# A change to a kernel

A Trainium2 kernel in raw Bass. Each change is traced through the code before it is run; then its result is given, and at the end why.

## The inputs

From the reference program:

~~~python
D_MODEL = 1024
BATCH = 1
SEQ = 256
DEPTH = 2
CHUNK = 64
Q_BLOCK = 128
HEAD_DIM = 64
N_HEADS_TOTAL = D_MODEL // HEAD_DIM
N_HEADS_B = N_HEADS_TOTAL // 4
N_HEADS_A = (N_HEADS_TOTAL - N_HEADS_B) // 2
N_HEADS_C = N_HEADS_TOTAL - N_HEADS_A - N_HEADS_B
DIFF_QK_DIM = HEAD_DIM // 2
DIFF_V_DIM = HEAD_DIM
WIDTH_A = N_HEADS_A * HEAD_DIM
WIDTH_B = N_HEADS_B * DIFF_V_DIM
WIDTH_C = N_HEADS_C * HEAD_DIM
B_QK_WIDTH = N_HEADS_B * 2 * DIFF_QK_DIM
D_MIX = WIDTH_A + WIDTH_B + WIDTH_C
IN_COLS = 3 * WIDTH_A + 2 * B_QK_WIDTH + WIDTH_B + 3 * WIDTH_C
LEFT_CHUNKS = 8
BAND = (LEFT_CHUNKS + 1) * CHUNK
REL_CLIP = 128
D_FF = 2816
NORM_EPS = 1e-6
NEG_INF = -1e30
FFN_RESIDUAL_WEIGHT = 0.5
MEM_LEN = 256
NSA_HEADS = 8
NSA_GROUPS = 2
NSA_HEAD_DIM = 64
CMP_BLOCK = 32
CMP_STRIDE = 16
CMP_HIDDEN = 4 * NSA_HEAD_DIM
SEL_BLOCK = 64
N_SEL = 16
WINDOW = 512
NSA_QBLOCK = 64
FORCE_SCORE = 1e4
GLA_HEADS = 4
GLA_HEAD_DK = 64
GLA_HEAD_DV = 128
GLA_RANK = 16
GLA_TAU = 16.0
def setup_inputs(seed=0):
    out = dict(first_inputs(seed))
    for name, value in second_inputs(seed + 1).items():
        if name != "x":
            out[name + "_2"] = value
    return out
def setup_inputs(seed=0):
    import zlib
    import numpy as np
    out = dict(_drawn_inputs(seed))
    spreads = {}
    factors = {'diff_lambda_q1': 3.687,
     'diff_lambda_k1': 8.0,
     'mem_2': 2.956,
     'ln_mix_2': 8.0,
     'b_merge_2': 8.0,
     'nsa_q_norm_2': 8.0,
     'nsa_k_norm_2': 8.0,
     'cmp_pe_2': 30.772,
     'gla_b_gate_2': 8.0,
     'gla_norm_2': 8.0,
     'mem_norm_2': 8.0,
     'mem_w_kv_2': 2.824,
     'mem_q_norm_2': 8.0,
     'mem_k_norm_2': 8.0,
     'ln_mlp_2': 5.934}
    for name, (base, spread) in spreads.items():
        noise = np.random.default_rng([zlib.crc32(name.encode()), seed]).standard_normal(out[name].shape)
        drawn = base * np.exp(spread * noise) if base else spread * noise
        out[name] = jnp.asarray(drawn.astype(out[name].dtype))
    for name, factor in factors.items():
        out[name] = (out[name] * factor).astype(out[name].dtype)
    return out
~~~

## The kernel

This version passes the check below. Parts that the changes do not touch are left out, as marked.

~~~python
import math
from contextlib import ExitStack
import numpy as np
import concourse.bass as bass
from concourse import mybir
F32 = mybir.dt.float32
F32R = mybir.dt.float32r
I32 = mybir.dt.int32
ALU = mybir.AluOpType
ACT = mybir.ActivationFunctionType
AX = mybir.AxisListType
P = 128
S = 256
MT = S // P
D = 1024
KD = D // P
L = 2
# ... lines 18 to 34 left out
PIECES = L * (PIECES1 + PIECES2)
STREAM = PIECES + RING
assert PIECES1 % RING == 0 and PIECES2 % RING == 0
LEVELS = (128, 64, 32, 16, 8, 4, 2, 1)
class At:
    def __init__(self, sem, value):
        self.sem, self.value = sem, value
class Queue:
    def __init__(self, engine, sem):
        self.engine, self.sem = engine, sem
        self.n, self.seen = 0, {}
    def after(self, *steps):
        for step in steps:
            if isinstance(step, At):
                self.engine.wait_ge(step.sem, step.value)
                continue
            queue, n = step
            if self.seen.get(id(queue), 0) < n:
                self.engine.wait_ge(queue.sem, n)
                self.seen[id(queue)] = n
        return self.engine
    def step(self, instruction):
        instruction.then_inc(self.sem, 1)
        self.n += 1
        return (self, self.n)
    def restart(self):
        self.n, self.seen = 0, {}
def build(nc, T):
    with ExitStack() as stack:
        build_in(nc, T, stack)
def build_in(nc, T, stack):
    def sb(name, shape, dtype=F32):
        return stack.enter_context(nc.sbuf_tensor(name, list(shape), dtype))
    def sem(name):
        return stack.enter_context(nc.semaphore(name))
    pe, dve, act, pool, sp = nc.tensor, nc.vector, nc.scalar, nc.gpsimd, nc.sync
    three = [pe.engine, act.engine, dve.engine]
# ... lines 72 to 80 left out
    memkv = sb("memkv", [P, MT, 1024])
# ... lines 82 to 85 left out
    special = sb("special", [P, 5888])
    extra = sb("extra", [P, 2048])
    small = sb("small", [P, 512])
    psum = stack.enter_context(nc.psum_tensor("psum", [P, 8, 512], F32))
    ident = consts[:, 0:128]
    tri = consts[:, 128:256]
    ones = consts[:, 256:384]
    strict = consts[:, 512:640]
    causal = consts[:, 640:896]
    cmp_table = consts[:, 896:928].rearrange("p (m n) -> p m n", m=MT)
    cmp_valid = consts[:, 928:960].rearrange("p (m n) -> p m n", m=MT)
    own_values = consts[:, 960:968]
    own_keys = consts[0:32, 968:970]
    inv_freq = consts[:, 976:984]
    f32 = lambda a: a.bitcast(F32)
    s_landed = [sem(f"s_landed{i}") for i in range(RING)]
    s_hi = sem("s_hi")
    s_lo = sem("s_lo")
# ... lines 104 to 110 stand in the diff
    s_prod = sem("s_prod")
    s_turn = sem("s_turn")
    s_ahi = sem("s_ahi")
    s_alo = sem("s_alo")
# ... lines 115 to 121 stand in the diff
        for slot in range(RING):
            sp.wait_ge(s_lo, turn * RING + slot + 1)
            sp.dma_start(raw[:, slot, :], T["stream"][(turn + 1) * RING + slot]).then_inc(s_landed[slot], 16)
    with pool.Fori(0, STREAM // RING) as turn:
        for slot in range(RING):
            pool.wait_ge(s_hi, turn * RING + slot + 1)
            pool.tensor_tensor(lo[:, slot, :], raw[:, slot, :], f32(hi[:, slot, :]),
                               ALU.subtract).then_inc(s_lo, 1)
    def round_piece(first, c):
        slot = c % RING
        act.wait_ge(s_landed[slot], first * (16 // RING) + 16 * (c // RING + 1))
        act.activation(hi[:, slot, :], raw[:, slot, :], ACT.Copy).then_inc(s_hi, 1)
    def next_piece(first, c):
        act.wait_ge(s_used, first + c + 1)
# ... lines 136 to 142 left out
    def strip(first, c, a_hi, a_lo, bank, between=None, parts=None):
        for j in range(4):
            slot = next_piece(first, c + j)
            PE.after(*(parts[j:j + 1] if parts else ()))
# ... lines 147 to 180 left out
                after_first(PE.step(last))
                for i in range(1, n_kt):
                    act.wait_ge(s_used, first + c + i + 1)
                    round_piece(first, c + i + AHEAD)
        return At(s_used, first + (c + n_kt + 1))
    def exp_and_ln():
        act.preload_act_table_set("natural_log_exp_and_others")
    def rsqrt(v, t, y, *ready):
        s = AC.step(AC.after(*ready).activation(t, v, ACT.Ln))
        s = AC.step(AC.after(s).activation(y, t, ACT.Exp, scale=-0.5))
        s = VE.step(VE.after(s, *ready).tensor_tensor(t, y, y, ALU.mult))
        s = VE.step(VE.after(s).tensor_tensor(t, t, v, ALU.mult))
        s = VE.step(VE.after(s).tensor_scalar(t, t, -0.5, 1.5, ALU.mult, ALU.add))
        return VE.step(VE.after(s).tensor_tensor(y, y, t, ALU.mult))
# ... lines 195 to 201 stand in the diff
        ss, t, y = cells
        for m in range(MT):
            s = AC.step(AC.after(*ready).activation(scratch[:, m, :], src[:, m, :], ACT.Square,
                                                    accum_out=ss[:, m:m + 1]))
        s = VE.step(VE.after(s).tensor_scalar(ss, ss, 1.0 / D, EPS, ALU.mult, ALU.add))
        return rsqrt(ss, t, y, s)
    def to_features(src, gain, out_hi, out_lo, banks, done):
        parts, turned = [], {}
        for m in range(MT):
            for pair, bank in enumerate(banks):
                pe_ = PE.after(*done[m])
                for i in range(2):
                    k = 2 * pair + i
                    t = pe_.transpose(psum[:, bank, i * S + m * P:i * S + m * P + P], src[:, m, k * P:k * P + P],
                                      ident)
                turned[pair] = PE.step(t) if m else None
        for pair, bank in enumerate(banks):
            kts = [(2 * pair + i, psum[:, bank, i * S:i * S + S]) for i in range(2)]
            for k, part in kts:
                a = AC.step(AC.after(turned[pair]).activation(out_hi[:, k, :], part, ACT.Copy,
                                                              scale=1.0 if gain is None else gain[:, k:k + 1]))
            for k, part in kts:
                b = VE.step(VE.after(a).scalar_tensor_tensor(out_lo[:, k, :], part,
                                                             1.0 if gain is None else gain[:, k:k + 1],
                                                             f32(out_hi[:, k, :]), ALU.mult, ALU.subtract))
            parts.append(b)
        return parts
    def add_norm(gain, bank, m, *ready):
# ... lines 230 to 234 left out
        VE.step(VE.after(s).tensor_scalar(v, ss, 1.0 / D, EPS, ALU.mult, ALU.add))
# ... lines 236 to 238 left out
        return VE.step(VE.after(s).scalar_tensor_tensor(x[:, m, :], work_post[:, m, :], y, x[:, m, :], ALU.mult,
                                                        ALU.add))
    def add_plain(bank, m, *ready):
        f = psum[:, bank + 2 * m:bank + 2 * m + 2, :].rearrange("p a b -> p (a b)")
        return VE.step(VE.after(*ready).tensor_tensor(x[:, m, :], x[:, m, :], f, ALU.add))
    def feed_forward(first, c, strips, gated, strips_before, parts, scale, finish):
# ... lines 245 to 249 left out
        def project(base, c, n, parts=None):
            pe.wait_ge(s_prod, n + 1)
            done = strip(base, c, h_hi, h_lo, 0, parts=parts)
            for q in (act, dve):
                q.wait_ge(done.sem, done.value)
# ... lines 255 to 289 left out
        project(first, c, n0, parts)
# ... lines 291 to 296 left out
        whole = left // per_turn
        if whole:
            with nc.Fori(0, whole, engines=three) as i:
# ... lines 300 to 323 left out
    def pipeline(units):
        states = [None] * len(units)
        def do(part, i):
            if 0 <= i < len(units) and units[i][part]:
                states[i] = units[i][part](i % 2, states[i])
# ... lines 329 to 335 left out
    stat = [[cell(8) for _ in range(6)] for _ in range(2)]
    def softmax_parts(slot, products, ready, tables, segments, row_tiles=False, scales=False):
# ... lines 338 to 345 left out
        for i, ((col, width), table) in enumerate(zip(segments, tables)):
# ... lines 347 to 351 left out
            else:
                a = VE.step(dve.tensor_tensor_reduce(prob[:, w], psum[:, bank, w], table, 1.0, HUGE, ALU.add, ALU.min,
# ... lines 354 to 406 left out
                s = AC.step(AC.after(end, *ready).activation(dst[:, m, :], src, ACT.Copy, scale=y[:, m:m + 1]))
            else:
                s = VE.step(VE.after(end, *ready).tensor_scalar(dst[:, m, :], src, y[:, m:m + 1], None, ALU.mult))
        return s
    def load(target, source, s=None, **how):
        act.dma_start(target, source, **how).then_inc(s or s_par, 16)
        loads[0] += not s
    loads = [0]
    x_cells = (cell(2), cell(2), cell(2))
    scale = x_cells[2]
    f_cells = (cell(2), cell(2), cell(2), cell(2))
    eps = cell(1)
    work_sq = big[:, 2048:4096].rearrange("p (m d) -> p m d", m=MT)
# ... lines 420 to 433 stand in the diff
    def end_layer():
        nc.multi_engine_barrier(three)
        for one in layer_sems:
            act.sem_clear(one)
        start_counts()
        nc.multi_engine_barrier(three)
        for queue in (PE, AC, VE):
            queue.restart()
        for reads in (score_read, prob_read, pt_read):
# ... lines 443 to 458 stand in the diff
    lam_t = special[:, 1280:1312]
    ob = special[:, 1536:2048]
    ob2 = special[:, 2048:2560]
    lb = [special[:, 2560 + 384 * i:2944 + 384 * i] for i in range(2)]
    lams = cell(8)
    c_ratio = [cell(2), cell(2)]
    r0 = cell(8)
# ... lines 466 to 472 stand in the diff
        for i in range(3):
# ... lines 474 to 480 stand in the diff
        for i, weight in enumerate((0.5, 1.0, 0.5)):
            post_ready = VE.step(dve.tensor_scalar(post[i], post[i], weight / -2, None, ALU.mult))
        VE.after(post_ready)
        done = feed_forward(first, 0, FFN_STRIPS, True, 0, parts, scale, lambda m, end: add_norm(post[0], 4, m, end))
        parts = to_features(x, pre1[:, 1, :], h_hi, h_lo, (2, 3, 4, 5), done)
        x_scale = row_scale(x, work_sq, x_cells, *done[1])
        s = VE.step(dve.tensor_scalar(band, band, -1.0, None, ALU.mult))
        band_ready = VE.step(VE.after(s).memset(band[0:64, :, 192:256], BIG))
        for i in range(2):
            s = VE.step(VE.after(s).tensor_tensor_reduce(lam_t, lam_in[:, 2 * i, :], lam_in[:, 2 * i + 1, :], 1.0,
                                                 0.0, ALU.mult, ALU.add, lams[:, i:i + 1]))
        s = AC.step(AC.after(s).activation(lams[:, 2:4], lams[:, 0:2], ACT.Exp))
        s = VE.step(VE.after(s).tensor_tensor(lams[:, 4:5], lams[:, 3:4], lams[:, 2:3], ALU.subtract))
        lam_ready = VE.step(VE.after(s).tensor_tensor(lams[:, 5:6], lams[:, 4:5], lam_c[:, 0:1], ALU.subtract))
        minus_lam = lams[:, 5:6]
        gain_ready = VE.step(dve.tensor_scalar(subln, subln, lam_c[:, 1:2], None, ALU.mult))
        done = {}
        def diff_units():
            units = []
            for h in range(NB):
                for m in range(MT):
                    def score(slot, _, h=h, m=m):
# ... lines 503 to 511 left out
                    def finish(slot, s, h=h, m=m):
# ... lines 513 to 519 left out
                        return VE.step(VE.after(c1).scalar_tensor_tensor(
                            prob[:, 0:keys], prob[:, S:S + keys], c_ratio[slot][:, 0:1], prob[:, 0:keys],
                            ALU.mult, ALU.add))
# ... lines 523 to 537 left out
        def diff():
# ... lines 539 to 550 left out
            s = VE.step(VE.after(s).tensor_reduce(ob_s, q3, AX.X, ALU.add))
            s = VE.step(VE.after(s).tensor_scalar(ob_s, ob_s, 1.0 / 64, EPS, ALU.mult, ALU.add))
# ... lines 553 to 555 left out
            s = VE.step(VE.after(s, gain_ready).tensor_tensor(o3, o3, subln.unsqueeze(1).broadcast_to((P, 8, 64)),
# ... lines 557 to 569 left out
        def head_units(col, kind, ready):
            units = []
            for h in range(6):
# ... lines 573 to 575 left out
                def band_score(slot, _, h=h, q=q, k=k):
# ... lines 577 to 582 left out
                def stick_score(slot, _, q=q, k=k):
# ... lines 584 to 601 left out
                def stick_turn(slot, s):
# ... lines 603 to 609 left out
                    s = VE.step(VE.after(t, *pt_read.get(slot, ())).tensor_tensor(w, lb[slot], psum[:, TURNED, 0:384],
                                                                                  ALU.add))
# ... lines 612 to 649 left out
        for i in range(COLS1 // 512):
            bank = 2 * (i % 2)
            PE.after(*([done[i - 2]] if i > 1 else []))
            end = strip(first, c, h_hi, h_lo, bank, between, None if i else parts)
# ... lines 654 to 665 left out
            while kt not in y_done:
                between()
            PE.after(y_done[kt])
            rows(first, c + i, kt, y_hi, y_lo, 0, i == 0, False)
            between()
        while work:
            between()
        PE.after(*(y_done[kt] for kt in OUT_ORDER[-2:]))
        x_done = []
        end = last_rows(first, c + KD - 2, OUT_ORDER[-2], 2, y_hi, y_lo, 0,
                        lambda end: x_done.append((add_norm(post[1], 0, 0, end),)))
        x_done.append((add_norm(post[1], 0, 1, end),))
        c += KD
        parts = to_features(x, pre1[:, 2, :], h_hi, h_lo, (4, 5, 6, 7), x_done)
# ... lines 680 to 685 stand in the diff
    masks = special[:, 0:1024].rearrange("p (i q) -> p i q", i=8)
    b_merge = special[:, 1024:4096]
    gain12 = special[:, 4096:4864]
    gla_gain = special[:, 4864:4865]
# ... lines 690 to 696 stand in the diff
    znq = big[:, 0:2048].rearrange("p (m c) -> p m c", m=MT)
    z3 = big[:, 2048:2640].rearrange("p (m c) -> p m c", m=MT)
    gqk = big[:, 2640:3664].rearrange("p (m c) -> p m c", m=MT)
    gv = big[:, 3664:4688].rearrange("p (m c) -> p m c", m=MT)
    gr = big[:, 4688:5712].rearrange("p (m c) -> p m c", m=MT)
    mq = big[:, 5712:6736].rearrange("p (m c) -> p m c", m=MT)
    merge = big[:, 6736:12880].rearrange("p (m c) -> p m c", m=MT)
    windows = [[big[:, 6736 + 512 * kv:7248 + 512 * kv]]
               + [w[:, 2 * kv:2 * kv + 2, :].rearrange("p a b -> p (a b)") for w in (y_hi, y_lo)] for kv in range(2)]
    doubled = big[:, 8784:9808]
    decays = merge[:, :, 2 * D:3 * D].rearrange("p m (l t) -> p m l t", l=4)
# ... lines 708 to 714 stand in the diff
    pc = extra[:, 1312:1568]
    pct = extra[:, 1568:1824]
    hid_rows = extra[0:32, 0:512]
# ... lines 718 to 724 stand in the diff
    mn16, sum16, inv16 = cell(16), cell(16), cell(16)
    s24, t24, y24 = cell(24), cell(24), cell(24)
    s8, t8, y8 = cell(8), cell(8), cell(8)
# ... lines 728 to 768 stand in the diff
            s2 = VE.step(VE.after(s).tensor_tensor(tmp, a_, b_, ALU.mult))
        s = VE.step(VE.after(s2).tensor_tensor(x1, tmps[0], tmps[1], ALU.subtract))
        return VE.step(VE.after(s).tensor_tensor(x2, tmps[2], tmps[3], ALU.add))
    def head_norm(flat, groups, width, scratch, cells, gain, *ready):
        v3 = flat.rearrange("p (g d) -> p g d", d=width)
        sq, t_, y_ = (c_[:, 0:groups] for c_ in cells)
        s = AC.step(AC.after(*ready).activation(scratch, flat, ACT.Square))
        s = VE.step(VE.after(s, *ready).tensor_reduce(sq, scratch.rearrange("p (g d) -> p g d", d=width), AX.X, ALU.add))
        s = VE.step(VE.after(s).tensor_scalar(sq, sq, 1.0 / width, EPS, ALU.mult, ALU.add))
        s = rsqrt(sq, t_, y_, s)
        s = VE.step(VE.after(s).tensor_tensor(v3, v3, y_.unsqueeze(2).broadcast_to((P, groups, width)), ALU.mult))
        if gain is None:
# ... lines 781 to 790 stand in the diff
        load(mem_gain, T["mem_gain"][layer])
# ... lines 792 to 807 stand in the diff
            sq8, t_8, y_8 = s8, t8, y8
            for m in range(MT):
                for h in range(4):
                    s = AC.step(AC.after(got["mq"], got["nsa"]).activation(
                        softf[:, P * (4 * m + h):P * (4 * m + h + 1)], mq[:, m, P * h:P * h + P], ACT.Square, accum_out=sq8[:, 4 * m + h:4 * m + h + 1]))
            s = VE.step(VE.after(s).tensor_scalar(sq8, sq8, 1.0 / P, EPS, ALU.mult, ALU.add))
            q_scale = rsqrt(sq8, t_8, y_8, s)
            yield
            for m in range(MT):
                for h in range(4):
                    s = AC.step(AC.after(got["mk"]).activation(
                        softf[:, 1024 + P * (4 * m + h):1024 + P * (4 * m + h + 1)], memkv[:, m, P * h:P * h + P],
                        ACT.Square, accum_out=k8[:, 4 * m + h:4 * m + h + 1]))
            s = VE.step(VE.after(s).tensor_scalar(k8, k8, 1.0 / P, EPS, ALU.mult, ALU.add))
            s = rsqrt(k8, kt8, ky8, s)
            k3 = memkv[:, :, 0:512].rearrange("p m (h d) -> p m h d", h=4)
# ... lines 824 to 829 left out
            s = turn_qk(mq, [(P * h, qT[:, h, :], mem_gain[:, 0:1]) for h in range(4)], (got["mq"], gain_ready))
            yield
            s = turn_qk(memkv, [(P * h, kT[:, h, :], mem_gain[:, 1:2]) for h in range(4)], (k_s,))
# ... lines 833 to 835 left out
            for h in range(4):
                def score(slot, _, h=h, s=s):
# ... lines 838 to 842 left out
                def out(slot, s, h=h):
                    pe_ = PE.after(s, *bank_read[OUT])
                    for k in range(2):
                        t = pe_.matmul(psum[:, OUT, 0:S], memkv[:, k, 512 + P * h:640 + P * h],
# ... lines 847 to 857 left out
        def nsa_prep():
# ... lines 859 to 862 left out
            ready = (s, got["nk"], gain_ready, *idle)
            for m in range(MT):
                a = AC.step(AC.after(*ready).activation(sq[:, m * 768:m * 768 + 768], z4[:, m, :], ACT.Square))
            s = VE.step(VE.after(a, *ready).tensor_reduce(s24, sq.rearrange("p (g d) -> p g d", d=64), AX.X, ALU.add))
            s = VE.step(VE.after(s).tensor_scalar(s24, s24, 1.0 / 64, EPS, ALU.mult, ALU.add))
# ... lines 868 to 873 left out
            for m in range(MT):
                s = VE.step(VE.after(s2).tensor_tensor(z4[:, m, :], z4[:, m, :], gain12, ALU.mult))
            yield
            for m in range(MT):
                q4 = z4[:, m, :].rearrange("p (h d) -> p h d", d=64)
                cos, sin = (trig[:, f, m, :].unsqueeze(1).broadcast_to((P, 12, 8)) for f in range(2))
# ... lines 880 to 896 left out
        def windows_of(kv):
# ... lines 898 to 907 left out
            for g in range(2):
                ps4 = psum[:, bank, g * S:g * S + S].rearrange("p (n j r) -> p r j n", j=8, r=2)
                for par in range(2):
                    for half in range(2):
                        pr = slice(64 * par, 64 * par + 64)
                        src = ps4[pr, par, :, half:half + 15]
                        a = VE.step(VE.after(z_).tensor_tensor(
                            whole[pr, 8 * half:8 * half + 8, g, 0:15], src,
                            pe_rows[pr, kv, 8 * half:8 * half + 8].unsqueeze(2).broadcast_to((64, 8, 15)), ALU.add))
# ... lines 917 to 936 left out
        def hidden():
            h_, a_, b_ = hid
# ... lines 939 to 945 left out
            s = VE.step(VE.after(s).tensor_scalar(a_, a_, 0.044715, 1.0, ALU.mult, ALU.add))
            s = VE.step(VE.after(s).tensor_tensor(a_, a_, h_, ALU.mult))
            s = VE.step(VE.after(s).tensor_scalar(a_, a_, -50.0, None, ALU.max))
            s = AC.step(AC.after(s).activation(a_, a_, ACT.Exp, scale=-2.0 * math.sqrt(2.0 / math.pi)))
            s = VE.step(VE.after(s).tensor_scalar(a_, a_, 1.0, None, ALU.add))
            s = VE.step(VE.after(s).reciprocal(b_, a_))
            got["hid"] = VE.step(VE.after(s).tensor_tensor(h_, h_, b_, ALU.mult))
        def nsa():
            hidden()
            yield
            h4 = hid[0].rearrange("p (k e n) -> p k e n", k=2, e=2)
            pe_ = PE.after(got["hid"], *bank_read[TURNED])
# ... lines 958 to 961 left out
            s = VE.step(VE.after(s).tensor_tensor_reduce(tmp32, kcn, kcn, 1.0, 0.0, ALU.mult, ALU.add, c1_[0:32, :]))
            s = VE.step(VE.after(s).tensor_scalar(c1_[0:32, :], c1_[0:32, :], 1.0 / 64, EPS, ALU.mult, ALU.add))
            s = rsqrt(c1_[0:32, :], c2_[0:32, :], c3_[0:32, :], s)
            s = VE.step(VE.after(s).scalar_tensor_tensor(kcn, kcn, c3_[0:32, 0:1], cmp_gain, ALU.mult, ALU.mult))
            s = rotate(kcn, 1, trig[0:32, 0, 2, :], trig[0:32, 1, 2, :], [tmp32[:, 8 * i:8 * i + 8] for i in range(4)],
# ... lines 967 to 970 left out
            r_ = VE.step(VE.after(got["hid"]).tensor_copy(
# ... lines 972 to 988 left out
            s = VE.step(VE.after(s).tensor_scalar(gates, gates, 1.0, None, ALU.add))
# ... lines 990 to 996 left out
            def cmp_score(slot, _):
# ... lines 998 to 1007 left out
                for m in range(MT):
                    s = VE.step(VE.after(t).tensor_tensor(g3(pc, m), g3(psum[:, bank, :], m), tab(cmp_table, m),
                                                          ALU.add))
# ... lines 1011 to 1018 left out
                s = VE.step(VE.after(s2).tensor_reduce(sum16, all3, AX.X, ALU.add))
# ... lines 1020 to 1037 left out
            for j in range(4):
                for b in range(2):
                    for g in range(2):
                        half = slice(64 * g, 64 * g + 64)
                        def score(slot, _, j=j, b=b, g=g, half=half):
# ... lines 1043 to 1050 left out
                            col = S * (j % 2)
                            if b == 0 and g == 0:
                                PE.after(got["pct"], *bank_read[OUT]).matmul(
                                    psum[:, OUT, col:col + S], vb[:, j * P:j * P + P], pct, start=True, stop=False,
                                    skip_group_check=True)
                            PE.after(s)
                            v = z3[:, :, b * P + 64 * g:b * P + 64 * g + 64]
                            t = PE.step(causal_out(slot, s, 64 * g, v, col, False, True))
                            pt_read[slot] = (t,)
                            if b == 1 and g == 1:
                                s = split_out(psum[:, OUT, col:col + S], y_hi[:, j, :], y_lo[:, j, :], t)
                                bank_read[OUT] = (s,)
                                y_done[0].append(s)
                        units.append((score, finish, lambda slot, s: turn_blocks(slot, s, BLOCKS), None, out))
# ... lines 1065 to 1070 stand in the diff
            for m in range(MT):
                t = pe_.transpose(psum[0:16, TURNED, m * P:m * P + P], z3[:, m, 280:296], ident)
            t = PE.step(t)
            qk = s
            s = VE.step(VE.after(t).tensor_copy(glow, psum[0:16, TURNED, 0:S]))
            bank_read[TURNED] = (s,)
            yield
            pe_ = PE.after(s, *score_read.get(0, ()))
            for i in range(2):
                t = pe_.matmul(psum[:, SCORE[0], i * S:i * S + S], w_gate[:, i * P:i * P + P], glow, start=True,
                               stop=True, skip_group_check=True)
            t = PE.step(t)
            zt, ab, b_sum = qT[:, 2:4, :], kT[:, 2:4, :], softf[:, 0:512].rearrange("p (i t) -> p i t", i=2)
            idle = idle_now()
            for i in range(2):
                s = VE.step(VE.after(t).tensor_scalar(zt[:, i, :], psum[:, SCORE[0], i * S:i * S + S],
                                                      b_gate[:, i:i + 1], None, ALU.add))
# ... lines 1088 to 1092 left out
            for i in range(2):
                s2 = VE.step(VE.after(s, *idle).tensor_tensor_scan(ab[:, i, :], consts[:, 256:512], zt[:, i, :], 0.0,
                                                                   ALU.mult, ALU.add))
# ... lines 1096 to 1098 left out
            q_buf = memkv[:, :, :].rearrange("p m c -> p (m c)").rearrange("p (l t) -> p l t", l=8)
# ... lines 1100 to 1102 left out
            for hp in range(2):
# ... lines 1104 to 1120 left out
                for hh in range(2):
                    for m in range(MT):
                        half_ = slice(64 * hh, 64 * hh + 64)
                        h = 2 * hp + hh
                        def score(slot, _, m=m, half_=half_, h=h, hp=hp, ready=ready):
# ... lines 1126 to 1138 left out
                            s = VE.step(VE.after(t).tensor_tensor(
                                prod.rearrange("p (i q) -> p i q", i=8),
                                psum[:, 4:6, :].rearrange("p a (i q) -> p (a i) q", i=4), masks, ALU.mult))
                            score_read[0] = score_read[1] = (s,)
                            s = VE.step(VE.after(s, *prob_read.get(slot, ())).tensor_reduce(
                                att[slot], prod.rearrange("p (i q) -> p q i", i=8), AX.X, ALU.add))
# ... lines 1145 to 1171 left out
            s = VE.step(VE.after(s).tensor_scalar(s8, s8, 1.0 / P, EPS, ALU.mult, ALU.add))
# ... lines 1173 to 1199 left out
        dests = {"mq": mq, "nq": znq[:, :, 0:512], "nk": znq[:, :, 512:1024], "z3": z3, "gqk": gqk, "gv": gv,
                 "mk": memkv[:, :, 0:512], "mv": memkv[:, :, 512:1024]}
        free = {0: (), 2: ()}
        n_merge = 0
        for i, name in enumerate(names):
# ... lines 1205 to 1218 left out
            else:
                end = strip(first, c, h_hi, h_lo, bank, between, parts if i == 0 else None)
            c += 4
            if name == "merge":
                cols = slice(512 * n_merge, 512 * n_merge + 512)
                for m in range(MT):
                    s = VE.step(VE.after(end, x_scale).scalar_tensor_tensor(
                        merge[:, m, cols], psum[:, bank + m, :], scale[:, m:m + 1], b_merge[:, cols], ALU.mult, ALU.add))
                n_merge += 1
            elif name == "gr":
                for m in range(MT):
                    s = AC.step(AC.after(end, x_scale).activation(gr[:, m, :], psum[:, bank + m, :], ACT.Silu,
                                                                  scale=scale[:, m:m + 1]))
                exp_and_ln()
            elif name in ("mk", "mv"):
                s = take_out(dests[name], bank, end, i % 2, m_cells[2], m_scale, x_scale)
            else:
                s = take_out(dests[name], bank, end, i % 2, scale, x_scale)
# ... lines 1237 to 1246 stand in the diff
                work.append(nsa_prep())
            if name == "mq":
                work.append(mem_attention())
            between()
        for m in range(MT):
            for b in (2, 0, 1):
                w = merge[:, m, b * D:b * D + D]
                gate_done = AC.step(AC.after(s).activation(w, w, ACT.Sigmoid))
        exp_and_ln()
        merge_done = []
        def take_branch(b, m, end):
            f = psum[:, 2 * m:2 * m + 2, :].rearrange("p a b -> p (a b)")
            g_ = merge[:, m, b * D:b * D + D]
            s = VE.step(VE.after(end, gate_done).tensor_tensor(g_, g_, f, ALU.mult))
            if b != 2:
                s = VE.step(VE.after(s).tensor_tensor(merged[:, m, :], merged[:, m, :], g_, ALU.add))
# ... lines 1263 to 1284 left out
        end = last_rows(first, c + 2, 2, 2, y_hi, y_lo, 0, lambda end: take_branch(0, 0, end))
        take_branch(0, 1, end)
        c += 4
        parts = to_features(merged, None, h_hi, h_lo, (4, 5, 6, 7), merge_done)
        for i in range(KD - 2):
            PE.after(parts[i // 2])
            rows(first, c + i, i, h_hi, h_lo, 0, i == 0, False)
        PE.after(parts[-1])
        x_done = []
        end = last_rows(first, c + KD - 2, KD - 2, 2, h_hi, h_lo, 0, lambda end: x_done.append((add_plain(0, 0, end),)))
        x_done.append((add_plain(0, 1, end),))
        c += KD
        parts = to_features(x, pre2[:, 1, :], h_hi, h_lo, (4, 5, 6, 7), x_done)
# ... lines 1298 to 1303 stand in the diff
    act.wait_ge(s_used, PIECES)
    round_piece(0, PIECES + AHEAD)
    act.dma_start(T["out"].rearrange("b (m p) d -> p (b m) d", p=P), x[:, :, :]).then_inc(s_out, 16)
    act.wait_ge(s_out, 16)
    act.wait_ge(s_lo, STREAM)
def pieces_of(w, cols):
    K, N = w.shape
    per = PIECE // cols
    a = w.reshape(K // P // per, per, P, N // cols, cols)
    return a.transpose(3, 0, 2, 1, 4).reshape(-1, P, PIECE)
def ffn_pieces(up, down, strips, rows_per):
    u = up.reshape(strips, 4, P, PIECE)
    d = down.reshape(strips, rows_per, P, PIECE)
# ... lines 1317 to 1319 left out
    return np.concatenate(out + [d[-1]])
def swiglu_pieces(gate, up, down):
    both = np.concatenate([gate.reshape(D, FFN_STRIPS, 256), up.reshape(D, FFN_STRIPS, 256)], 2).reshape(D, -1)
    return ffn_pieces(pieces_of(both, 512), pieces_of(down, 1024), FFN_STRIPS, 2)
def stream_of(a):
    parts = []
    for l in range(L):
# ... lines 1327 to 1329 left out
        w = np.concatenate([qb, kb, vb, qc, kc, vc, qa, ka, va], 1)
        parts += [swiglu_pieces(a["ffn1_w_gate"][l], a["ffn1_w_up"][l], a["ffn1_w_down"][l]),
# ... lines 1332 to 1334 left out
    for l in range(L):
# ... lines 1336 to 1338 left out
        pad = np.zeros((D, 216), np.float32)
        before = np.concatenate([ks, kw, kc, vc, q, mq, gr, vs, vw, g, gl, pad, gq, gk, gv], 1)
        wb = a["w_branch_2"][l]
        nsa_rows = wb[0].reshape(2, 4, 64, D).transpose(1, 0, 2, 3).reshape(512, D)
        parts += [pieces_of(before[:, 0:512], 512), pieces_of(a["mem_w_kv_2"][l], 512), pieces_of(before[:, 512:], 512),
# ... lines 1344 to 1347 left out
    parts.append(np.zeros((STREAM - PIECES, P, PIECE), np.float32))
    out = np.concatenate(parts)
    assert out.shape[0] == STREAM, out.shape
    return out
def shape_constants():
    p, q = np.arange(P)[:, None], np.arange(P)[None, :]
    keys = np.arange(S)[None, :]
    c = np.zeros((P, 1024), np.float32)
# ... lines 1356 to 1363 left out
        c[:, 896 + 16 * m:912 + 16 * m] = np.where(seen, 0, BIG)
        c[:, 928 + 16 * m:944 + 16 * m] = seen
    c[:, 960:968] = p // 16 == np.arange(8)[None, :]
    c[:32, 968:970] = p[:32] // 16 == np.arange(2)[None, :]
    c[:, 976:984] = np.power(np.float32(500000.0), -np.arange(8, dtype=np.float32) / 8)
    dist = np.abs(P + p - keys).astype(np.float32)
    late = np.where((keys // 64) > (P + p) // 64, BIG, 0).astype(np.float32)
    slopes = np.exp2(-8.0 * np.arange(1, NB + 1, dtype=np.float32) / NB)
    alibi = np.concatenate([np.float32(s) * dist + late for s in slopes], 1).astype(np.float32)
    masks = np.zeros((P, 8, P), np.float32)
    for i, half in enumerate(LEVELS[1:]):
        masks[:, i] = (p // (2 * half) == q // (2 * half)) & (p % (2 * half) < half) & (q % (2 * half) >= half)
    masks[:, 7] = p == q
# ... lines 1377 to 1382 stand in the diff
    import concourse.bacc as bacc
    from concourse.bass_utils import run_bass_kernel_spmd
    a = {k: np.asarray(v) for k, v in inputs.items()}
    consts, alibi, masks, lam = shape_constants()
    rel = np.clip(P - np.arange(-127, 256), -128, 128) + 128
    band = a["rel_bias"][:, :, rel]
    at = np.arange(S)[None, :] - np.arange(P)[:, None] + 127
# ... lines 1390 to 1401 stand in the diff
        "b_gate": by_tile(a["gla_b_gate_2"]),
        "b_merge": a["b_merge_2"].reshape(L, -1),
        "gain12": np.concatenate([np.tile(a["nsa_q_norm_2"], (1, 8)), np.tile(a["nsa_k_norm_2"][:, 1], (1, 2)),
                                  np.tile(a["nsa_k_norm_2"][:, 2], (1, 2))], 1),
        "gla_gain": a["gla_norm_2"],
        "mem_gain": np.stack([a["mem_q_norm_2"], a["mem_k_norm_2"]], 2),
        "cmp_gain": a["nsa_k_norm_2"][:, 0],
    }
    nc = bacc.Bacc("TRN2", target_bir_lowering=False, num_devices=1)
    T, feed = {}, {}
    for name, v in arrays.items():
        feed[f"in_{name}"] = np.ascontiguousarray(v)
        T[name] = nc.dram_tensor(f"in_{name}", v.shape, mybir.dt.from_np(v.dtype), kind="ExternalInput").ap()
    T["out"] = nc.dram_tensor("out", (1, S, D), F32, kind="ExternalOutput").ap()
    build(nc, T)
    return run_bass_kernel_spmd(nc, [feed], core_ids=[0]).results[0]["out"]
~~~

## The check

Each version is built for the chip and then run in the instruction-level simulator with its race detector on. The run must end, and the outputs must be finite and agree with the reference within bounds. A version can fail by a data race, a semaphore race, a deadlock, NaN or inf, wrong values, a read of memory that it has not written, or a refusal by the build. The simulator fills memory that was never written with NaN and refuses most reads of bytes that still belong to an earlier tile.

## Change 1, to the kernel above

~~~diff
--- before.py
+++ after.py
@@ -104,7 +104,8 @@
     s_used = sem("s_used")
     PE, AC, VE = (Queue(e, sem(n)) for e, n in ((pe, "s_pe"), (act, "s_act"), (dve, "s_dve")))
     s_pre = sem("s_pre")
-    s_mem = sem("s_mem")
+    s_pre2 = sem("s_pre2")
+    s_masks = sem("s_masks")
     s_par = sem("s_par")
     s_gu = sem("s_gu")
     s_silu = sem("s_silu")
@@ -115,7 +116,7 @@
     s_down = sem("s_down")
     s_out = sem("s_out")
     ffn_sems = [s_gu, s_silu, s_prod, s_turn, s_ahi, s_alo, s_down]
-    layer_sems = [PE.sem, AC.sem, VE.sem, s_pre, s_mem, s_par] + ffn_sems
+    layer_sems = [PE.sem, AC.sem, VE.sem, s_par] + ffn_sems
     for slot in range(RING):
         sp.dma_start(raw[:, slot, :], T["stream"][slot]).then_inc(s_landed[slot], 16)
     with sp.Fori(0, STREAM // RING - 1) as turn:
@@ -195,7 +196,7 @@
     small_at = [0]
     def cell(n):
         small_at[0] += n
-        assert small_at[0] <= 512, small_at
+        assert small_at[0] <= 500, small_at
         return small[:, small_at[0] - n:small_at[0]]
     def row_scale(src, scratch, cells, *ready):
         exp_and_ln()
@@ -420,14 +421,18 @@
     work_act = big[:, 0:1024].rearrange("p (m d) -> p m d", m=MT)
     work_prod = big[:, 1024:2048].rearrange("p (m d) -> p m d", m=MT)
     work_post = big[:, 4096:6144].rearrange("p (m d) -> p m d", m=MT)
+    pre1 = special[:, 1024:1048].rearrange("p (i k) -> p i k", i=3)
+    pre2 = special[:, 5536:5560].rearrange("p (i k) -> p i k", i=3)
+    hid = [extra[:, 512 + 128 * i:640 + 128 * i] for i in range(3)]
+    trig = extra[:, 1872:1920].rearrange("p (f m i) -> p f m i", f=2, m=3)
     s_const = sem("s_const")
+    load(x[:, :, :], T["x"].rearrange("b (m p) d -> p (b m) d", p=P), s_const)
     load(consts[:, :], T["consts"], s_const)
-    load(x[:, :, :], T["x"].rearrange("b (m p) d -> p (b m) d", p=P), s_const)
-    load(special[:, 0:1024], T["special1"], s_const)
+    load(pre1, T["pre1"][0], s_pre)
     for c in range(AHEAD):
         round_piece(0, c)
     for queue in (PE, AC, VE):
-        queue.engine.wait_ge(s_const, 48)
+        queue.engine.wait_ge(s_const, 32)
     def start_counts():
         act.sem_inc(s_prod, 1)
         act.sem_inc(s_turn, 1)
@@ -443,16 +448,49 @@
             reads.clear()
         bank_read[TURNED] = bank_read[OUT] = ()
         loads[0] = 0
+    def load_next(layer):
+        load(pre2, T["pre2"][layer], s_pre2)
+        load(memkv[:, :, :], T["mem"].rearrange("b (m p) d -> p (b m) d", p=P), s_pre2)
+    pos_i = small[:, 500:503].bitcast(I32)
+    pos_f = small[:, 504:507]
+    s_rot = sem("s_rot")
+    s = VE.step(dve.memset(small[:, 500:503], 0.0))
+    AC.after(s)
+    for m in range(MT):
+        load(pos_i[:, m:m + 1], T["positions"].rearrange("b (p o) -> p (b o)", o=1)[m * P:m * P + P, :], s_rot)
+    ends = T["positions"].rearrange("b (n t) -> (b n) t", t=16)
+    for g in range(2):
+        load(pos_i[16 * g:16 * g + 15, 2:3], ends[1:16, 15:16], s_rot, allow_slow_non_contiguous=True)
+    dve.wait_ge(s_rot, 64)
+    s = VE.step(dve.tensor_copy(pos_f, pos_i))
+    ang = hid[0][:, 0:48].rearrange("p (f m i) -> p f m i", f=2, m=3)
+    angf, turns, turns_i = hid[0][:, 0:48], hid[1][:, 0:48], hid[2][:, 0:48].bitcast(I32)
+    for m in range(3):
+        s = VE.step(VE.after(s).tensor_scalar(ang[:, 1, m, :], inv_freq, pos_f[:, m:m + 1], None, ALU.mult))
+    s = VE.step(VE.after(s).tensor_copy(ang[:, 0], ang[:, 1]))
+    s = VE.step(VE.after(s).tensor_scalar(turns, angf, 1.0 / (2 * math.pi), None, ALU.mult))
+    s = VE.step(VE.after(s).tensor_copy(turns_i, turns))
+    s = VE.step(VE.after(s).tensor_copy(turns, turns_i))
+    rest = 2 * math.pi - 6.28125
+    c_mid = float(np.float32(np.round(rest * 2 ** 21) / 2 ** 21))
+    for part in (6.28125, c_mid, rest - c_mid):
+        s = VE.step(VE.after(s).scalar_tensor_tensor(angf, turns, -part, angf, ALU.mult, ALU.add))
+    s = VE.step(VE.after(s).tensor_scalar(angf[:, 0:24], angf[:, 0:24], math.pi / 2, None, ALU.add))
+    for _ in range(2):
+        s = VE.step(VE.after(s).tensor_scalar(turns, angf, math.pi, -2 * math.pi, ALU.is_gt, ALU.mult))
+        s = VE.step(VE.after(s).tensor_tensor(angf, angf, turns, ALU.add))
+        s = VE.step(VE.after(s).tensor_scalar(turns, angf, -math.pi, 2 * math.pi, ALU.is_lt, ALU.mult))
+        s = VE.step(VE.after(s).tensor_tensor(angf, angf, turns, ALU.add))
+    s = VE.step(VE.after(s).tensor_scalar(angf, angf, 3.1415925, -3.1415925, ALU.min, ALU.max))
+    s = AC.step(AC.after(s).activation(extra[:, 1872:1920], angf, ACT.Sin))
     dve.memset(eps, EPS)
-    loads[0] = 0
+    load_next(0)
     act.sem_inc(s_used, 1)
-    start_counts()
-    nc.multi_engine_barrier(three)
+    end_layer()
     z1 = big[:, 0:6144].rearrange("p (m c) -> p m c", m=MT)
     post = [big[:, 6144 + 1024 * i:7168 + 1024 * i] for i in range(3)]
     band = big[:, 9216:10752].rearrange("p (h k) -> p h k", h=NA)
     alibi = special[:, 0:1024].rearrange("p (h k) -> p h k", h=NB)
-    pre1 = special[:, 1024:1048].rearrange("p (i k) -> p i k", i=3)
     lam_in = special[:, 1056:1056 + 128].rearrange("p (i k) -> p i k", i=4)
     lam_c = special[:, 1184:1186]
     subln = special[:, 1216:1280]
@@ -466,7 +504,7 @@
     ob_s, ob_t, ob_y = cell(8), cell(8), cell(8)
     with nc.Fori(0, L, engines=three) as layer:
         first = layer * PIECES1
-        load(pre1, T["pre1"][layer], s_pre)
+        load(special[:, 0:1024], T["special1"])
         load(lam_in, T["lams"][layer].partition_broadcast(P))
         load(lam_c, T["lam_const"][layer].partition_broadcast(P))
         load(subln, T["subln"][layer].partition_broadcast(P))
@@ -474,7 +512,7 @@
             load(post[i], T["post1"][layer, i].partition_broadcast(P))
         load(band, T["band"][layer])
         for queue in (AC, VE):
-            queue.engine.wait_ge(s_pre, 16)
+            queue.engine.wait_ge(s_pre, layer * 16 + 16)
         parts = to_features(x, pre1[:, 0, :], h_hi, h_lo, (2, 3, 4, 5), ((), ()))
         AC.after(row_scale(x, work_sq, x_cells))
         dve.wait_ge(s_par, 16 * loads[0])
@@ -680,6 +718,8 @@
         s = row_scale(x, work_sq, x_cells, *x_done[1])
         AC.after(s)
         VE.after(s)
+        AC.after(parts[-1])
+        load(pre1, T["pre1"][layer + 1], s_pre)
         feed_forward(first, c, FFN_STRIPS, True, FFN_STRIPS, parts, scale, lambda m, end: add_norm(post[2], 4, m, end))
         assert c + FFN_PIECES == PIECES1
         end_layer()
@@ -690,7 +730,6 @@
     w2 = special[:, 4992:5248].rearrange("p (k e d) -> p k e d", k=2, e=2)
     w_gate = special[0:16, 5248:5504]
     pe_rows = special[:, 5504:5536].rearrange("p (k j) -> p k j", k=2)
-    pre2 = special[:, 5536:5560].rearrange("p (i k) -> p i k", i=3)
     b_gate = special[:, 5560:5562]
     mem_gain = special[:, 5568:5570]
     cmp_gain = special[0:32, 5824:5888]
@@ -708,7 +747,6 @@
     merged = merge[:, :, 2 * D:3 * D]
     softf = soft[:, :, :, :].rearrange("p a b c -> p (a b c)")
     vb = extra[:, 0:512]
-    hid = [extra[:, 512 + 128 * i:640 + 128 * i] for i in range(3)]
     hid_rep = extra[:, 896:1152].rearrange("p (e c) -> p e c", e=2)
     kb = extra[0:32, 1152:1280]
     kbd = extra[:, 1280:1312]
@@ -718,7 +756,6 @@
     att = [pc[:, 0:128], pc[:, 128:256]]
     att_off = pct[:, 0:128]
     gates = extra[:, 1824:1872].rearrange("p (m c) -> p m c", m=MT)
-    trig = extra[:, 1872:1920].rearrange("p (f m i) -> p f m i", f=2, m=3)
     glow = extra[0:16, 512:768]
     kcn = extra[0:32, 1920:1984]
     tmp32 = extra[0:32, 1984:2048]
@@ -728,41 +765,6 @@
     m_cells = (cell(2), cell(2), cell(2))
     k8, kt8, ky8 = cell(8), cell(8), cell(8)
     c1_, c2_, c3_ = cell(1), cell(1), cell(1)
-    pos_i = small[:, 500:503].bitcast(I32)
-    pos_f = small[:, 504:507]
-    assert small_at[0] <= 500
-    s_rot = sem("s_rot")
-    s = VE.step(dve.memset(small[:, 500:503], 0.0))
-    AC.after(s)
-    for m in range(MT):
-        load(pos_i[:, m:m + 1], T["positions"].rearrange("b (p o) -> p (b o)", o=1)[m * P:m * P + P, :], s_rot)
-    ends = T["positions"].rearrange("b (n t) -> (b n) t", t=16)
-    for g in range(2):
-        load(pos_i[16 * g:16 * g + 15, 2:3], ends[1:16, 15:16], s_rot, allow_slow_non_contiguous=True)
-    load(special[:, 0:1024], T["masks"], s_rot)
-    dve.wait_ge(s_rot, 80)
-    s = VE.step(dve.tensor_copy(pos_f, pos_i))
-    ang = hid[0][:, 0:48].rearrange("p (f m i) -> p f m i", f=2, m=3)
-    angf, turns, turns_i = hid[0][:, 0:48], hid[1][:, 0:48], hid[2][:, 0:48].bitcast(I32)
-    for m in range(3):
-        s = VE.step(VE.after(s).tensor_scalar(ang[:, 1, m, :], inv_freq, pos_f[:, m:m + 1], None, ALU.mult))
-    s = VE.step(VE.after(s).tensor_copy(ang[:, 0], ang[:, 1]))
-    s = VE.step(VE.after(s).tensor_scalar(turns, angf, 1.0 / (2 * math.pi), None, ALU.mult))
-    s = VE.step(VE.after(s).tensor_copy(turns_i, turns))
-    s = VE.step(VE.after(s).tensor_copy(turns, turns_i))
-    rest = 2 * math.pi - 6.28125
-    c_mid = float(np.float32(np.round(rest * 2 ** 21) / 2 ** 21))
-    for part in (6.28125, c_mid, rest - c_mid):
-        s = VE.step(VE.after(s).scalar_tensor_tensor(angf, turns, -part, angf, ALU.mult, ALU.add))
-    s = VE.step(VE.after(s).tensor_scalar(angf[:, 0:24], angf[:, 0:24], math.pi / 2, None, ALU.add))
-    for _ in range(2):
-        s = VE.step(VE.after(s).tensor_scalar(turns, angf, math.pi, -2 * math.pi, ALU.is_gt, ALU.mult))
-        s = VE.step(VE.after(s).tensor_tensor(angf, angf, turns, ALU.add))
-        s = VE.step(VE.after(s).tensor_scalar(turns, angf, -math.pi, 2 * math.pi, ALU.is_lt, ALU.mult))
-        s = VE.step(VE.after(s).tensor_tensor(angf, angf, turns, ALU.add))
-    s = VE.step(VE.after(s).tensor_scalar(angf, angf, 3.1415925, -3.1415925, ALU.min, ALU.max))
-    s = AC.step(AC.after(s).activation(extra[:, 1872:1920], angf, ACT.Sin))
-    end_layer()
     def rotate(q4, heads_n, cos, sin, tmps, s):
         x1, x2 = q4[..., 0:8], q4[..., 8:16]
         for tmp, a_, b_ in ((tmps[0], x1, cos), (tmps[1], x2, sin), (tmps[2], x2, cos), (tmps[3], x1, sin)):
@@ -781,10 +783,10 @@
             return s
         return VE.step(VE.after(s).tensor_tensor(v3, v3, gain.unsqueeze(1).broadcast_to((P, groups, width)),
                                                  ALU.mult))
+    act.wait_ge(s_pre, 16 * (L + 1))
+    load(special[:, 0:1024], T["masks"], s_masks)
     with nc.Fori(0, L, engines=three) as layer:
         first = layer * PIECES2 + L * PIECES1
-        load(pre2, T["pre2"][layer], s_pre)
-        load(memkv[:, :, :], T["mem"].rearrange("b (m p) d -> p (b m) d", p=P), s_mem)
         for target, name in ((w2, "w2"), (w_gate, "w_gate"), (pe_rows, "pe"), (b_gate, "b_gate")):
             load(target, T[name][layer])
         load(gla_gain, T["gla_gain"][layer].rearrange("(p o) -> p o", o=1))
@@ -792,16 +794,11 @@
         for target, name in ((b_merge, "b_merge"), (gain12, "gain12")):
             load(target, T[name][layer].partition_broadcast(P))
         load(cmp_gain, T["cmp_gain"][layer].partition_broadcast(32))
-        for queue in (AC, VE):
-            queue.engine.wait_ge(s_pre, 16)
+        for queue in (PE, AC, VE):
+            queue.engine.wait_ge(s_pre2, layer * 32 + 32)
         c = 0
         parts = to_features(x, pre2[:, 0, :], h_hi, h_lo, (4, 5, 6, 7), ((), ()))
         x_scale = row_scale(x, work_sq, x_cells)
-        for queue in (PE, VE):
-            queue.engine.wait_ge(s_par, 16 * loads[0])
-        s = VE.step(dve.tensor_scalar(gain12[:, 0:512], gain12[:, 0:512], -0.125, None, ALU.mult))
-        gain_ready = VE.step(VE.after(s).tensor_scalar(mem_gain[:, 0:1], mem_gain[:, 0:1], -128.0 ** -0.5, None,
-                                                       ALU.mult))
         y_done = {b: [] for b in range(3)}
         got = {}
         def mem_attention():
@@ -1065,6 +1062,7 @@
             yield from pipeline(units)
         tmp_v = hid[1][:, 0:64]
         def gla():
+            dve.wait_ge(s_masks, 16)
             s = turn_qk(gqk, [(P * i, qT[:, i, :], 0.125) for i in range(2)]
                         + [(256 + P * i, kT[:, i, :], 1.0) for i in range(2)], (got["gqk"],))
             pe_ = PE.after(*bank_read[TURNED])
@@ -1237,10 +1235,13 @@
             free[bank] = (s,)
             got[name] = s
             if name == "nk":
-                for queue in (PE, AC, VE):
-                    queue.engine.wait_ge(s_mem, 16)
                 mem_parts = to_features(memkv, pre2[:, 2, :], y_hi, y_lo, (4, 5, 6, 7), ((), ()))
                 m_scale = row_scale(memkv, mem_sq, m_cells)
+                for queue in (PE, VE):
+                    queue.engine.wait_ge(s_par, 16 * loads[0])
+                s = VE.step(dve.tensor_scalar(gain12[:, 0:512], gain12[:, 0:512], -0.125, None, ALU.mult))
+                gain_ready = VE.step(VE.after(s).tensor_scalar(mem_gain[:, 0:1], mem_gain[:, 0:1], -128.0 ** -0.5, None,
+                                                               ALU.mult))
             if name == "mv":
                 work.append(make_windows())
             if name == "nq":
@@ -1298,6 +1299,8 @@
         s = row_scale(x, work_sq, x_cells, *x_done[1])
         AC.after(s)
         VE.after(s)
+        AC.after(parts[-1])
+        load_next(layer + 1)
         feed_forward(first, c, MLP_STRIPS, False, 0, parts, scale, lambda m, end: add_plain(4, m, end))
         assert c + MLP_STRIPS * 8 == PIECES2
         end_layer()
@@ -1377,6 +1380,8 @@
     lam = [0.8 - 0.6 * math.exp(-0.3 * l) for l in range(L)]
     lam = np.array([[v, 1.0 - v] for v in lam], np.float32)
     return c, alibi, masks.reshape(P, 1024), lam
+def for_next(a):
+    return np.concatenate([a, a[-1:]])
 def by_tile(g):
     return np.ascontiguousarray(np.swapaxes(g.reshape(g.shape[:-1] + (-1, P)), -1, -2))
 def kernel(**inputs):
@@ -1390,12 +1395,12 @@
     arrays = {
         "stream": stream_of(a), "x": a["x"], "mem": a["mem_2"], "positions": a["positions_2"].astype(np.int32),
         "consts": consts, "special1": alibi, "masks": masks, "lam_const": lam,
-        "pre1": np.stack([by_tile(a[n]) for n in ("ffn1_pre_g", "mix_pre_g", "ffn2_pre_g")], 2),
+        "pre1": for_next(np.stack([by_tile(a[n]) for n in ("ffn1_pre_g", "mix_pre_g", "ffn2_pre_g")], 2)),
         "post1": np.stack([a[n] for n in ("ffn1_post_g", "mix_post_g", "ffn2_post_g")], 1),
         "lams": np.stack([a["diff_lambda_" + n] for n in ("q1", "k1", "q2", "k2")], 1),
         "subln": a["diff_subln_g"],
         "band": np.ascontiguousarray(band[:, :, at].transpose(0, 2, 1, 3)),
-        "pre2": np.stack([by_tile(a[n]) for n in ("ln_mix_2", "ln_mlp_2", "mem_norm_2")], 2),
+        "pre2": for_next(np.stack([by_tile(a[n]) for n in ("ln_mix_2", "ln_mlp_2", "mem_norm_2")], 2)),
         "w2": np.ascontiguousarray(a["cmp_w2_2"].reshape(L, 2, 2, P, 64).transpose(0, 3, 1, 2, 4)),
         "w_gate": a["gla_w_gate_2"],
         "pe": np.ascontiguousarray(a["cmp_pe_2"].reshape(L, 2, 16, P).transpose(0, 3, 1, 2)),
~~~

### Trace

1. Hunks in order.
   - Semaphores: `s_mem` goes, `s_pre2` and `s_masks` come. `layer_sems` loses `s_pre` and `s_mem`.
   - `cell` asserts 500, not 512.
   - `pre1`, `pre2`, `hid`, `trig` are defined early at their old places. `x` is loaded before `consts`, and the `special1` load leaves. `pre1` layer 0 is loaded on `s_pre`, and the `s_const` wait drops to 32.
   - New `load_next`. The rotary preamble moves before phase 1, and `end_layer()` replaces `start_counts()` and one barrier.
   - Phase 1: `special1` is loaded per layer on `s_par`, the `s_pre` wait becomes `layer * 16 + 16`, and `pre1[layer + 1]` is prefetched before the last feed-forward.
   - Phase 2: act waits for `s_pre` 48, then loads masks on `s_masks`. Three engines wait for `s_pre2`, the `s_par` wait and gain scaling move to "nk", `gla` waits for `s_masks`, and `load_next(layer + 1)` precedes the MLP.
   - Host: `for_next` appends a copy of the last layer to `pre1` and `pre2`.

2. `s_const`: two loads, x and consts, each add 16. The wait of 32 is the full total. The Trainium skill's DMA page says partial counts prove nothing; here the sum of both loads leaves neither count partial. DVE reads `inv_freq` after it, and PE reads `ident` after it.

3. Rotary preamble. The memset of `small[:, 500:503]` is followed by `AC.after(s)`, then four DMAs: two position columns and two `ends`. `dve.wait_ge(s_rot, 64)` equals 4 × 16; the old 80 counted masks too. Partitions 15 and 31 of column 2 hold the memset zero. Each DVE operation after the `tensor_copy` into `pos_f`, up to the final clamp, carries `VE.after(s)`. Sin waits for the final clamp. Could a cell collide with columns 500 to 506? The assertion at 500 forbids it.

4. `end_layer` in the preamble. VE.sem and AC.sem now hold counts, and a bare start of phase 1 would find stale ones. `end_layer` barriers, clears PE, AC, VE, `s_par` and the ffn semaphores, runs `start_counts()`, barriers again and calls `queue.restart()`. So `s_prod` and `s_turn` still get their single starting increments, and now after the clear. The Sin followed at once by `end_layer()` is the same adjacency as in the removed block. `score_read` and the other dicts are not defined anywhere in the printed text between this place and the loop; their definitions are in left-out lines.

5. Is `s_used`, `s_pre`, `s_pre2` or `s_landed` cleared there while a DMA is in flight? None is in `layer_sems`. `s_pre` and `s_pre2` were removed from clearing or never listed, so the flying `load_next(0)` increments survive.

6. `s_pre` by number. Preamble 16; layer 0 waits 16; its prefetch makes 32; layer 1 waits 32; its prefetch makes 48. After the loop `act.wait_ge(s_pre, 16 * (L + 1))` is 48. Can the prefetch increment overtake VE's wait for 16? It is issued after `AC.after(parts[-1])`, a VE step later in VE's program than that wait, so no.

7. Does the prefetch overwrite `pre1` while `pre1[:, 2, :]` is read? The ACT reads precede the VE steps `b` through `VE.after(a)`, and `parts[-1]` is the last `b`. Act has waited for it, so both readers are finished. Feed-forward receives `scale`, not `pre1`.

8. Overlap of `pre1` (special 1024:1048) with phase 2's `b_merge` (1024:4096). The last prefetch lands somewhere during feed-forward or later. The `b_merge` load is issued by act after its wait for 48. That wait closes the write-write hazard. Masks go to special 0:1024, whose alibi readers finished before `end_layer`'s barrier.

9. Phase 1 `s_par`: special1, lam_in, lam_c, subln, three post, band make 8 loads, and `loads[0]` was reset to 0 by `end_layer`. DVE waits for 128 and it is DVE that takes the tables in `tensor_tensor_reduce`. Layer 1 rewrites alibi after the barrier, as band is rewritten.

10. `s_pre2`: `load_next(0)` puts two DMAs on it, total 32; layer 0 waits 32. `load_next(1)` makes 64; layer 1 waits 64. `load_next(2)` makes 96 with no waiter. Indices: the by-tile stack is [2, 128, 3, 8], `for_next` makes it 3 long, so index 2 is inside; `T["mem"]` takes no layer index. The same holds for `pre1[layer + 1]`.

11. Does anything in phase 1 overwrite early-loaded `memkv`, `pre2` (5536:5560) or `trig` (extra 1872:1920)? Printed phase 1 views of `special` end at 2560 + 768 = 3328. `z1`, `post` and `band` lie in `big`. No printed phase 1 line names `extra` or `memkv`. Left-out lines of phase 1 could, but nothing printed shows it.

12. Inside phase 2, `pre2` has neighbours `pe_rows` to 5536 and `b_gate` from 5560; disjoint. `memkv` is rescaled in attention and reused as `q_buf` by gla. `load_next(layer + 1)` comes after `x_done`, `to_features` and `AC.after(parts[-1])`. PE consumed attention and gla results before the branch products, whose results feed x, so all memkv users precede on a semaphore chain. The MLP's printed arguments do not include memkv.

13. The `s_par` wait moved to "nk". Phase 2 counts w2, w_gate, pe, b_gate, gla_gain, mem_gain, b_merge, gain12, cmp_gain: 9, so 144. The masks load carries its own semaphore and is not counted. Is a parameter read earlier? The stream puts the ks, kw, kc, vc piece first, so "nk" is first, and no `work` printed as appended exists yet. Its `take_out` uses `scale`. `make_windows`, which reads `pe_rows`, is appended at "mv"; `nsa_prep` and `mem_attention` later still. `gain_ready` is a local of `build_in` set before those generators run.

14. In that block `s` is rebound after `free[bank] = (s,)` and `got[name] = s`, so bank release and `got["nk"]` keep the eviction step. Old `s_mem` waits on three engines are replaced by `s_pre2` waits on PE, AC and VE at the layer top. In the "nk" block PE also waits for `s_par`, before using `w2` and `w_gate`. Act never waited for `s_par`; its `mem_gain` reads follow VE steps issued after DVE's wait: `gain_ready` and `k_s`.

15. Masks: printed reader is the VE multiply in gla's score, after `dve.wait_ge(s_masks, 16)`. Never cleared, so layer 1 passes at once. No cycle: act issues this load before the loop.

16. Activation tables: Sin is now the last function before phase 1. `to_features` uses Copy, which the skill's ScalarE page lists in every set; `row_scale` starts with `exp_and_ln()`, before Square, Ln and Exp.

17. End of kernel: the last `load_next` has no waiter. It writes memkv and pre2, which nothing reads afterwards, and `s_pre2` is not cleared. The MLP and the output DMA follow it. No printed access conflicts.

18. Weighing: no printed fault. The riskiest accesses are the prefetches over live buffers. Act's waits on `row_scale`'s VE steps, which come after `parts[-1]`, close the reads, and the wait for 48 closes the `b_merge` overlap. What remains is hidden phase 1 use of `extra` or `memkv`. The forecast is a pass.

Verdict before the run: it passes the check (chance of passing: 85 in 100).

### Result

The version passed the check.

## Why change 1 passed

A near version failed with a data race:

~~~text
RaceCondition: Single-core race (core 0)
WRITE(special) without proper synchronization with prior op WRITE(special) that updates s_pre to 48, but this WRITE only waited on s_pre >= 32. Both are SDMA packets (numbered per (queue, engine) ring, over the whole run, in the order their producers registered them): prior is packets on HWDGE queue of Activation (qActDynamicHW) engines 0,1,2,3,4,5,6,7,8,9,10,11,12,13,14,15 (#26 on engine 0); current is packets on HWDGE queue of Activation (qActDynamicHW) engines 0,1,2,3,4,5,6,7,8,9,10,11,12,13,14,15 (#34 on engine 0): same ring (engine 0), but no packet from #26 up to (not including) #34 carr [cut]
[cut]
~~~

From that version to this one:

~~~diff
--- before.py
+++ after.py
@@ -784,4 +784,5 @@
         return VE.step(VE.after(s).tensor_tensor(v3, v3, gain.unsqueeze(1).broadcast_to((P, groups, width)),
                                                  ALU.mult))
+    act.wait_ge(s_pre, 16 * (L + 1))
     load(special[:, 0:1024], T["masks"], s_masks)
     with nc.Fori(0, L, engines=three) as layer:
~~~

The weakest place is the last trip of the phase 1 loop. `load(pre1, T["pre1"][layer + 1], s_pre)` is issued before the last feed-forward and raises `s_pre` from 32 to 48, but no later trip waits for it. `end_layer()` barriers the compute engines; it waits for no DMA.

`pre1` is `special[:, 1024:1048]`, and phase 2 loads `b_merge` into `special[:, 1024:4096]` from the same Activation queue. The rule is on the skill's DMA page: two DMAs on one queue or engine are not ordered, and only the full completion count shows that the data has landed. `act.wait_ge(s_pre, 16 * (L + 1))` waits for 48 before the masks load and the loads of the phase 2 loop are issued.

The near version differs by that line alone. Its message names two writes of `special`: the prior one updates `s_pre` to 48, and the current one waited only for 32, the count layer 1 needed. Only the last prefetch raises `s_pre` to 48. The current write is likely the `b_merge` load, since the masks stop at column 1024; the message prints no columns. The kernel before the change waited for each `pre1` load with `queue.engine.wait_ge(s_pre, 16)` in the same trip, so none was in flight at the phase boundary. The simulator pass does not settle the chip; a chip run is not run.

The trace in hindsight. The forecast was right. Steps 6 and 8 decided it: the count reaches 48 after the loop, and the wait for 48 closes the overlap of 1024:1048 with 1024:4096. One detail of step 4 is false: the Sin is not followed at once by `end_layer()` as in the removed block, because `dve.memset(eps, EPS)`, `load_next(0)` and `act.sem_inc(s_used, 1)` now stand between them; the verdict does not rest on it. Step 11 left open a phase 1 use of `extra` or `memkv` in unprinted lines; the pass settles that doubt for the simulator. Step 12 rested partly on unprinted consumers of `memkv`, step 13 on the unprinted `names` list, inferred from the stream order, and step 14 on the unprinted definition of `k_s`.

To carry over. When a load becomes a prefetch for the next trip, check the last trip's extra load: before any later DMA writes overlapping bytes, even from the same queue, the issuing engine must be ordered after that load's completion, as it is here by its own wait for the full completion count.
